# A change to a kernel

A Trainium2 kernel in raw Bass. Each change is traced through the code before it is run; then its result is given, and at the end why.

## The inputs

From the reference program:

~~~python
D_MODEL = 1024
BATCH = 1
SEQ = 512
DEPTH = 2
N_MIXERS = 2
N_A = (DEPTH + 1) // 2
N_B = DEPTH // 2
MLA_HEADS = 16
MLA_Q_RANK = 512
MLA_KV_RANK = 256
MLA_NOPE = 64
MLA_ROPE = 32
MLA_V = 64
MLA_IN = MLA_Q_RANK + MLA_KV_RANK + MLA_ROPE
DSA_HEADS = 16
DSA_KV_HEADS = 4
DSA_GROUP = DSA_HEADS // DSA_KV_HEADS
DSA_HEAD_DIM = 64
IDX_HEADS = 8
IDX_DIM = 64
TOPK_MAX = 256
DSA_IN = (DSA_HEADS * DSA_HEAD_DIM + 2 * DSA_KV_HEADS * DSA_HEAD_DIM
          + IDX_HEADS * IDX_DIM + IDX_DIM + IDX_HEADS)
MEM_LEN = 256
XA_HEADS = 4
XA_HEAD_DIM = D_MODEL // XA_HEADS
FFN_HIDDEN = -(-8 * D_MODEL // (3 * 256)) * 256
REL_BUCKETS = 32
REL_MAX_DIST = 128
Q_BLOCK = 128
ROPE_BASE = 10000.0
LN_EPS = 1e-5
RMS_EPS = 1e-6
ALPHA = (2 * DEPTH) ** 0.25
BETA = (8 * DEPTH) ** -0.25
gather_rows = jax.vmap(lambda table, idx: table[idx])
DEPTH_2 = 1
ATTN_W = D_MODEL // 2
N_ATTN_HEADS = 8
HEAD_DIM = ATTN_W // N_ATTN_HEADS
POOL_W = D_MODEL - ATTN_W
D_FF = 2816
CONV_W = 3
def setup_inputs(seed=0):
    out = dict(first_inputs(seed))
    for name, value in second_inputs(seed + 1).items():
        if name != "x":
            out[name + "_2"] = value
    return out
def setup_inputs(seed=0):
    import zlib
    import numpy as np
    out = dict(_drawn_inputs(seed))
    spreads = {}
    factors = {'mla_q_norm': 8.0,
     'mla_kv_norm': 8.0,
     'norm1_g_2': 8.0,
     'norm2_g_2': 8.0,
     'pool_scale_2': 3.237,
     'ffn_conv_b_2': 8.0,
     'final_g_2': 2.878}
    for name, (base, spread) in spreads.items():
        noise = np.random.default_rng([zlib.crc32(name.encode()), seed]).standard_normal(out[name].shape)
        drawn = base * np.exp(spread * noise) if base else spread * noise
        out[name] = __import__('jax').numpy.asarray(drawn.astype(out[name].dtype))
    for name, factor in factors.items():
        out[name] = (out[name] * factor).astype(out[name].dtype)
    return out
~~~

## The kernel

This version passes the check below. Parts that the changes do not touch are left out, as marked.

~~~python
from contextlib import ExitStack
import numpy as np
import concourse.bass as bass
from concourse import mybir
ALU = mybir.AluOpType
ACT = mybir.ActivationFunctionType
F32 = mybir.dt.float32
F32R = mybir.dt.float32r
BF16 = mybir.dt.bfloat16
I32 = mybir.dt.int32
P = 128
S, D, MEM = 512, 1024, 256
# ... lines 13 to 28 left out
UW = 2048
STAGES = [
# ... lines 31 to 36 left out
    ("fox_u", 2, 4), ("fox_f", 1, 1), ("fox_qk", 4, 8), ("fox_v", 2, 8), ("fox_pool", 1, 4), ("fox_o", 4, 8),
    ("ffn_in2", 22, 44), ("ffn_down2", 11, 0),
]
UNIT0, TILE0, UNITS, TILES = {}, {}, {}, {}
_u, _t = 0, 4
for _name, _nu, _nt in STAGES:
    UNIT0[_name], TILE0[_name], UNITS[_name], TILES[_name] = _u, _t, _nu, _nt
# ... lines 44 to 46 left out
LOADED = []
for _name, _nu, _ in STAGES:
    for _ in range(_nu):
        LOADED.append((LOADED[-2] if len(LOADED) > 1 else 0) + 16 * LOADS.get(_name, 2))
STEP0 = {"mla": 4, "xa0": 68, "dsa": 84, "xa1": 148, "fox": 164}
FILLS = ["x0", "mla_o", "ln0", "xa0_o", "dsa_o", "ln3", "xa1_o", "fox_o"]
# ... lines 53 to 115 left out
def build_program(nc, A, consts, out):
    ctx = ExitStack()
    with ctx:
# ... lines 119 to 132 left out
        RAW = keep("RAW", [P, 2, UW])
        WH = keep("WH", [P, 2, UW], F32R)
        WL = keep("WL", [P, 2, UW], F32R)
# ... lines 136 to 254 left out
        w_loaded = [sem("w_loaded0"), sem("w_loaded1")]
        slot_cleared = sem("slot_cleared")
        w_hi = sem("w_hi")
        w_split = sem("w_split")
        tile_ready = sem("tile_ready")
# ... lines 260 to 308 left out
        keys_padded = sem("keys_padded")
# ... lines 310 to 391 left out
        EVEN0 = {"mla_o": 1, "fox_o": 1 + HEADS // 2}
        W_HALF = [slice(0, UW // 2), slice(UW // 2, UW)]
        SHARED = {"ln1": UNIT0["xa_o0"] + 5, "ln2": UNIT0["ffn_down0"] + 12,
                  "ln4": UNIT0["xa_o1"] + 5, "ln5": UNIT0["ffn_down1"] + 12}
# ... lines 396 to 398 left out
        def f32(ap):
            return ap.bitcast(F32)
# ... lines 401 to 452 left out
        SOURCES = {
# ... lines 454 to 456 left out
            "fox_qk": wide(fox_w, 0), "fox_v": wide(fox_w, 1024), "fox_f": narrow(fox_w, 1536, P),
            "fox_u": wide(fox_w, 1544), "fox_pool": pool_w, "fox_o": wide(A["w_out_2"][0], 0),
# ... lines 459 to 467 left out
        def _(sp):
# ... lines 469 to 477 left out
            def load(name, i, j):
                u0 = UNIT0[name]
                slot = (u0 + j) % 2
                src = SOURCES[name] if name in SOURCES else None
                if not (isinstance(i, int) and u0 + i < 2):
                    sp.wait_ge(w_split, i + (u0 - 1))
                parts = src(i, RAW[:, slot, :])
                for dst, part in parts:
                    sp.dma_start(dst, part).then_inc(w_loaded[slot], 16)
# ... lines 487 to 567 left out
        def split_hi(act, u, par, wait):
            act.wait_ge(w_loaded[par], wait[2])
            if wait[0] is not None:
                act.wait_ge(wait[0], wait[1])
            nc.scalar.activation(WH[:, par, :], RAW[:, par, :], ACT.Copy).then_inc(w_hi, 1)
        def split_lo(dve, u, par):
            dve.wait_ge(w_hi, u + 1)
            nc.vector.tensor_tensor(WL[:, par, :], RAW[:, par, :], f32(WH[:, par, :]),
                                    ALU.subtract).then_inc(w_split, 1)
        def next_hi(act, name, i, j, used, count):
            u = UNIT0[name] + 2
            if isinstance(i, int) and u + i >= N_UNITS:
                return
            par = (UNIT0[name] + j) % 2
            loads = LOADED[u + i] if isinstance(i, int) else (i - j) * 16 + LOADED[u + j]
            split_hi(act, u + i, par, (used, count, loads))
        def next_lo(dve, name, i, j):
            u = UNIT0[name] + 2
            if isinstance(i, int) and u + i >= N_UNITS:
                return
            split_lo(dve, u + i, (UNIT0[name] + j) % 2)
        @block.tensor
        def _(pe):
# ... lines 591 to 609 left out
            def wcols(slot, n, k0, k1, nch=DC):
                return [(WH[:, slot, c * n + k0:c * n + k1], WL[:, slot, c * n + k0:c * n + k1]) for c in range(nch)]
            def xpairs(hi=XH, lo=XL, nch=DC, c0=0):
                return [(hi[:, c0 + c, :], lo[:, c0 + c, :]) for c in range(nch)]
            def wait_unit(name, i):
                pe.wait_ge(w_split, i + (UNIT0[name] + 1))
            def wide_stage(name, xs, fill=None, order=range(DC), behind=None, halves=False, amid=None):
                def first():
                    wait_unit(name, 0)
                    slot = UNIT0[name] % 2
# ... lines 620 to 629 left out
                def unit(i, j):
                    wait_unit(name, i)
                    slot = (UNIT0[name] + j) % 2
# ... lines 633 to 678 left out
            def in_halves(name, xs, fill, amid=None):
                t = TILE0[name]
                slots = [(UNIT0[name] + u) % 2 for u in range(2)]
# ... lines 682 to 800 left out
            slot = UNIT0["mla_in"] % 2
            wait_unit("mla_in", 0)
            for c in range(DC):
                pe.wait_ge(x_split, FILL0["x0"] + max(c, 1) + 1)
                for k in range(2):
                    w = slice(256 * c + P * k, 256 * c + P * k + P)
                    ops = [(a[:, slot, w], b[:, c, :]) for a, b in ((WH, XH), (WH, XL), (WL, XH))]
# ... lines 808 to 815 left out
            def down_tiles(i, first, n):
                wait_unit("mla_in", i)
                for k in range(n):
                    t = t0 + first + k
                    tile_start(t)
                    w = wcols((UNIT0["mla_in"] + i) % 2, P * n, P * k, P * k + P)
# ... lines 822 to 827 left out
            def up_keys_values(i):
                wait_unit("mla_ukv", i)
                slot = (UNIT0["mla_ukv"] + i) % 2
# ... lines 831 to 858 left out
            for i in range(4):
                wait_unit("mla_uq", i)
                slot = (UNIT0["mla_uq"] + i) % 2
# ... lines 862 to 893 left out
            def cross_attention(layer, stage):
# ... lines 895 to 897 left out
                def unit(first):
                    def one(i, j):
                        v = i + first
                        wait_unit(name, v)
                        slot = (UNIT0[name] + j) % 2
# ... lines 903 to 943 left out
            def down_stage(f):
                name = f"ffn_down{f}"
                def unit(i, j, first, last):
                    wait_unit(name, i)
                    pe.wait_ge(hid_split, i * 2 + (FC * f + 2))
                    slot = (UNIT0[name] + j) % 2
                    for n in (6, 7, 0, 1, 2, 3, 4, 5) if first else range(DC):
# ... lines 951 to 953 left out
                        for c in range(2):
                            x = i * 2 + c
                            w = [h[:, slot, D * c + P * n:D * c + P * n + P] for h in (WH, WL)]
# ... lines 957 to 984 left out
            slot = UNIT0["dsa_ki"] % 2
# ... lines 986 to 1008 left out
            for i in range(4):
                wait_unit("dsa_q", i)
                slot = (UNIT0["dsa_q"] + i) % 2
# ... lines 1012 to 1029 left out
            slot = UNIT0["dsa_k"] % 2
# ... lines 1031 to 1035 left out
            row_tiles(TILE0["dsa_v"], wcols(UNIT0["dsa_v"] % 2, 256, 0, 256), 256)
# ... lines 1037 to 1042 left out
            def bias_group(kb, kg2, par):
                n = NQ - kb
                done = sum(4 * (NQ - b) for b in range(kb))
                pe.wait_ge(bias_free, kg2 * 2 * n + (BIAS_CREDIT + done + (par - 1) * n))
                for k in range(8):
                    by_act = kb < 3 and k % 4 == 0
                    if by_act:
                        pe.wait_ge(steps_act, kg2 * 4 + (8 * kb + 2 * par + k // 4 + 1))
                    elif kb < 3:
                        pe.wait_ge(steps_dve, kg2 * 12 + (24 * kb + 6 * par + k - k // 4))
                    else:
                        pe.wait_ge(steps_dve, kg2 * 16 + (72 + 8 * par + k + 1))
                    for qb in range(kb, NQ):
                        for part in range(3):
                            mm = nc.tensor.matmul(bank[4 * par + qb][:, 64 * k:64 * k + 64],
# ... lines 1058 to 1060 left out
            for kb in range(NQ):
                with pe.Fori(0, 2) as kg2:
                    for par in range(2):
                        bias_group(kb, kg2, par)
# ... lines 1065 to 1078 left out
            pe.wait_ge(keys_padded, 2)
# ... lines 1080 to 1087 left out
            slot = UNIT0["fox_f"] % 2
# ... lines 1089 to 1092 left out
            for i in range(2):
                wait_unit("fox_v", i)
                row_tiles(TILE0["fox_v"] + 4 * i, wcols((UNIT0["fox_v"] + i) % 2, 256, 0, 256), 256)
            wait_unit("fox_pool", 0)
            slot = UNIT0["fox_pool"] % 2
            for g in range(4):
                t = TILE0["fox_pool"] + g
                tile_start(t)
                pe.wait_ge(pool_split, g + 1)
                three(bank[t % 4][:, :], [(WH[:, slot, P * g:P * g + P], WL[:, slot, P * g:P * g + P])],
                      [(PLH[:, g, :], PLL[:, g, :])]).then_inc(tile_ready, 1)
            pe.wait_ge(tile_free, TILE0["fox_o"])
            pe.wait_ge(gates_set, 4)
            pe.wait_ge(gates_in, 16 * 6)
            pe.wait_ge(keys_padded, 4)
# ... lines 1108 to 1114 left out
            attention("fox", 1, 8, fox_logits, head_av("fox", pair_of_heads(VF)), o_split("fox_o", FILL0["fox_o"] + 4),
                      not_staged)
            wide_stage("fox_o", xpairs(), "fox_o", (4, 5, 6, 7, 0, 1, 2, 3))
# ... lines 1118 to 1143 left out
        def _(act):
# ... lines 1145 to 1150 left out
            split_hi(act, 0, 0, (None, 0, LOADED[0]))
# ... lines 1152 to 1155 left out
            split_hi(act, 1, 1, (None, 0, LOADED[1]))
            def after_unit(name, i, j, tiles_through):
                next_hi(act, name, i, j, tile_ready, tiles_through)
            t0 = TILE0["mla_in"]
            def down_out(i, first, dsts):
# ... lines 1161 to 1163 left out
                after_unit("mla_in", i, i, t0 + first + len(dsts))
# ... lines 1165 to 1202 left out
            after_unit("mla_ukv", 0, 0, TILE0["mla_ukv"] + 8)
# ... lines 1204 to 1207 left out
            after_unit("mla_ukv", 1, 1, TILE0["mla_ukv"] + 16)
            for i in range(4):
# ... lines 1210 to 1214 left out
                after_unit("mla_uq", i, i, TILE0["mla_uq"] + 3 * i + 3)
# ... lines 1216 to 1255 left out
            def wide_units(name, per_unit, pairs=None):
                def unit(i, j):
                    per_unit(i, j)
                    after_unit(name, i, j, i * 2 + (TILE0[name] + 2))
# ... lines 1260 to 1262 left out
            def proj_and_memory(stage, layer):
                for i in range(4):
# ... lines 1265 to 1269 left out
                    after_unit(stage, i, i, TILE0[stage] + 2 * i + 2)
# ... lines 1271 to 1347 left out
            def cross_attention(layer, stage):
                proj_and_memory(stage, layer)
                name = f"xa_kv{layer}"
                def kv(first):
                    def unit(i, j):
# ... lines 1353 to 1361 left out
                        after_unit(name, v, j, v * 2 + (TILE0[name] + 2))
# ... lines 1363 to 1382 left out
                for i in range(4):
                    if i in (0, 3):
                        mod_load(MOD_N * layer + i // 3)
                    after_unit(f"xa_o{layer}", i, i, TILE0[f"xa_o{layer}"] + 2 * i + 2)
                half_ln(f"ln{3 * layer + 1}")
            def hidden(f):
                name = f"ffn_in{f}"
                def unit(i, j):
# ... lines 1391 to 1395 left out
                    if early:
                        after_unit(name, i, j, t + 2)
# ... lines 1398 to 1412 left out
                    if f < 2 and not early:
                        after_unit(name, i, j, t + 2)
                    act.wait_ge(tile_free, t + 2)
                    copy(HH[:, bass.ds(i, 1), :], HF[:, j, :]).then_inc(hid_hi, 1)
                    if f == 2 and not early:
                        after_unit(name, i, j, t + 2)
# ... lines 1419 to 1433 left out
            for i in range(2):
                after_unit("dsa_qi", i, i, TILE0["dsa_qi"] + 2 * i + 2)
# ... lines 1436 to 1447 left out
            after_unit("dsa_ki", 0, 0, t + 3)
            for i in range(4):
# ... lines 1450 to 1459 left out
                after_unit("dsa_q", i, i, TILE0["dsa_q"] + 2 * i + 2)
# ... lines 1461 to 1464 left out
            after_unit("dsa_k", 0, 0, TILE0["dsa_k"] + 2)
# ... lines 1466 to 1486 left out
            def bias_out(kb, kg2, par):
                act.wait_ge(step_used, kg2 * 16 + (32 * kb + 8 * par + 8 + 8))
                for qb in range(kb, NQ):
                    src = bank[4 * par + qb][:, :].rearrange("q (k h) -> q h k", h=HEADS)
                    k0 = kg2 * 64 + (32 * par + P * kb + BOFF[qb])
                    copy(BI[:, :, bass.ds(k0, 32)], src).then_inc(bias_free, 1)
            steps(0, 0, (0, 4))
            act.wait_ge(scores_moved, 1)
            for n in range(1, 12):
                steps(n // 4, n % 4, (0, 4))
                bias_out((n - 1) // 4, (n - 1) % 4 // 2, (n - 1) % 2)
            bias_out(2, 1, 1)
            with act.Fori(0, 2) as kg2:
                for par in range(2):
                    bias_out(3, kg2, par)
            def o_copy(g, hh):
                r = head_rows(hh)
                copy(QD[r, hh // 2, :], bank[6 + hh % 2][r, :]).then_inc(o_copied, 1)
            act.sem_inc(o_copied, 2)
            attention("dsa", 1, 16, None, o_copy)
            for c in range(DC):
                act.wait_ge(o_copied, 2 + HEADS)
                if c == 0:
                    act.wait_ge(av_done, STEP0["dsa"] + 64)
                copy(XH[:, c, :], QD[:, c, :]).then_inc(x_hi, 1)
            after_unit("dsa_v", 0, 0, TILE0["dsa_v"] + 4)
            cross_attention(1, "dsa_o")
            hidden(1)
            def rms(name, ready, var_bank, gain, offset, hi, before=None):
                norm(name, ready, var_bank, lambda c: gain[:, c:c + 1],
                     None if offset is None else (lambda c: offset[:, c:c + 1]), False, hi, XT, before=before)
            next_hi(act, "ffn_down1", 10, 10, y_ready, 2 * DC)
            for h in range(2):
                half_squared_by_act("ln5", h)
            half_deviation("ln5", 0)
            half_shift("ln5", 0)
            half_deviation("ln5", 1)
            half_shift("ln5", 1, range(2))
            half_deviation("rms1", 0)
            act.wait_ge(mod_out, 4)
            half_shift("rms1", 0)
            half_shift("ln5", 1, range(2, DC))
            half_deviation("rms1", 1)
            half_shift("rms1", 1)
            for i in range(2):
                after_unit("fox_u", i, i, TILE0["fox_u"] + 2 * i + 2)
                for k in range(2):
                    t = TILE0["fox_u"] + 2 * i + k
                    act.wait_ge(tile_ready, t + 1)
                    copy(UF[:, 2 * i + k, :], bank[t % 4][:, :]).then_inc(tile_free, 1)
            t = TILE0["fox_f"]
            act.wait_ge(tile_ready, t + 1)
            act.wait_ge(gate_in, 16)
            nc.scalar.activation(FG[:, 0, :], bank[t % 4][:, :], ACT.Identity, bias=BF[:, 0:1]).then_inc(tile_free, 1)
            act.wait_ge(tile_free, t + 1)
            nc.scalar.activation(FG[:, 1, :], FG[:, 0, :], ACT.Abs).then_inc(f_act, 1)
            act.wait_ge(f_act, 1)
            nc.scalar.activation(FG[:, 1, :], FG[:, 1, :], ACT.Exp, scale=-1.0).then_inc(f_act, 1)
            act.wait_ge(f_act, 2)
            nc.scalar.activation(FG[:, 1, :], FG[:, 1, :], ACT.Ln, bias=EPS[:, 2:3]).then_inc(f_act, 1)
            after_unit("fox_f", 0, 0, t + 1)
            for i in range(4):
                for k in range(2):
                    t = TILE0["fox_qk"] + 2 * i + k
                    act.wait_ge(tile_ready, t + 1)
                    if i < 2:
                        copy(QF[:, 2 * i + k, :], bank[t % 4][:, :]).then_inc(tile_free, 1)
                    else:
                        copy(QF[0:64, 2 * i + k, :], bank[t % 4][0:64, :])
                        copy(KO[64:128, 2 * i + k - 4, :], bank[t % 4][64:128, :]).then_inc(tile_free, 1)
                after_unit("fox_qk", i, i, TILE0["fox_qk"] + 2 * i + 2)
                act.wait_ge(pool_dve, POOL_DONE[i])
                copy(PLH[:, i, :], PW[:, 0, :]).then_inc(pool_hi, 1)
            for i in range(2):
                for k in range(NQ):
# ... lines 1562 to 1568 stand in the diff
                sc = COLS["pool_scale"] + g
                nc.scalar.activation(UF[:, g, :], bank[t % 4][:, :], ACT.Copy, scale=COL[:, sc:sc + 1]).then_inc(tile_free, 1)
# ... lines 1571 to 1577 stand in the diff
                nc.scalar.activation(SQ2[c // 4][:, c % 4, :], XT[:, c, :], ACT.Square).then_inc(gate_squared, 1)
            for i in range(4):
                gate_square(2 * i)
                if i < 3:
                    after_unit("fox_o", i, i, TILE0["fox_o"] + 2 * i + 2)
                    gate_square(2 * i + 1)
            for h in range(2):
                if h == 0:
                    act.wait_ge(half_in, 5)
                else:
                    act.wait_ge(tile_free, TILE0["fox_o"] + DC)
                nc.scalar.activation(half_square(DC - 1, h), XT[:, DC - 1, HALF[h]], ACT.Square).then_inc(gate_squared, 1)
            for h in range(2):
                half_deviation("rms2", h)
                half_shift("rms2", h)
            hidden(2)
            final = COLS["final"]
            def end_gain(c):
                nc.scalar.activation(GX[:, c, :], XT[:, c, :], ACT.Copy,
                                     scale=COL[:, final + c:final + c + 1]).then_inc(gained_act, 1)
            for c in range(DC):
                act.wait_ge(y_free, DC * 2 + c + 1)
                nc.scalar.activation(SQT[:, c, :], XT[:, c, :], ACT.Square).then_inc(end_squared, 1)
                if c in (1, 3, 5, 6):
                    end_gain(c)
            act.wait_ge(end_var, 1)
            nc.scalar.activation(RS[:, :], bank[4][:, 0:NQ], ACT.Ln, bias=EPS[:, 1:2]).then_inc(end_std, 1)
            act.wait_ge(end_std, 1)
            nc.scalar.activation(RI[:, :], RS[:, :], ACT.Exp, scale=-0.5).then_inc(end_std, 1)
            act.wait_ge(end_std, 2)
            for b, right in ((0, 0), (2, 0), (1, 1), (3, 1)):
                act.wait_ge(f_mm, NQ * right + b + 1)
                src = bank[5 + b if b < NQ - 1 else 0] if right else bank[b]
                nc.scalar.activation(ON[:, b, S * right:S * right + S], src[:, :], ACT.Copy,
                                     scale=RI[:, b:b + 1]).then_inc(out_act, 1)
            for n, b in enumerate((1, 3)):
                act.wait_ge(out_act, 3 + n)
                act.dma_start(out[0, P * b:P * b + P, S:D], ON[:, b, S:D]).then_inc(stored, 16)
        @block.vector
        def _(dve):
            for s in (max_done, negmax_done, rsum_done, probs_ready):
                dve.sem_inc(s, 4)
            dve.sem_inc(even_split, 1)
            nc.vector.memset(VR[:, :, :], 0.0).then_inc(cols_done, 1)
            for k, value in enumerate((LN_EPS, RMS_EPS, 1.0)):
                nc.vector.memset(EPS[:, k:k + 1], value).then_inc(eps_done, 1)
            nc.vector.memset(BF[:, :], 0.0).then_inc(eps_done, 1)
            split_lo(dve, 0, 0)
            for c in range(DC):
                dve.wait_ge(x_upper, c + 1)
                nc.vector.tensor_tensor(XL[:, c, :], bank[c][:, :], f32(XH[:, c, :]), ALU.subtract).then_inc(x_split, 1)
            split_lo(dve, 1, 1)
            two_pi = 2.0 * np.pi
            c1 = float(np.float32(6.28125))
            rest = np.array(two_pi - c1, np.float32).view(np.uint32) & np.uint32(0xFFFFF000)
            c2 = float(rest.view(np.float32))
            c3 = float(np.float32(two_pi - c1 - c2))
            magic = float(1.5 * 2 ** 23)
            edge = 3.1415925
            n = [0]
            def link(ins):
                n[0] += 1
                ins.then_inc(trig, 1)
                dve.wait_ge(trig, n[0])
            dve.wait_ge(pos_in, 16)
            dve.wait_ge(small_in, 32)
            link(nc.vector.tensor_copy(TRN[:, :], POSI[:, :]))
            link(nc.vector.tensor_scalar(ANG[:, :], TRN[:, :], KC[:, K_FREQ:K_FREQ + 1], None, ALU.mult))
            for k in range(2):
# ... lines 1647 to 1655 left out
                if k == 0:
                    next_lo(dve, "mla_in", 0, 0)
# ... lines 1658 to 1672 left out
            def rank_lows(cs, count):
                for n, c in enumerate(cs):
                    dve.wait_ge(c_affine, count + 2 * n + 2)
                    nc.vector.tensor_tensor(CL[:, c, :], CR[:, c, :], f32(CH[:, c, :]), ALU.subtract).then_inc(c_split, 1)
# ... lines 1677 to 1684 left out
            for i in range(1, 3):
                next_lo(dve, "mla_in", i, i)
            normalise_rank(1, (4, 5), 0)
            rank_lows((4, 5), 2)
            next_lo(dve, "mla_in", 3, 3)
            dve.wait_ge(trig_act, 1)
            rope(0)
            next_lo(dve, "mla_ukv", 0, 0)
            normalise_rank(0, (0, 1, 2, 3), 3)
            rank_lows((0, 1, 2, 3), 10)
            next_lo(dve, "mla_ukv", 1, 1)
            for i in range(4):
                rope(i + 1)
                next_lo(dve, "mla_uq", i, i)
# ... lines 1699 to 1747 left out
            def o_lo(fill, hi0):
                def out_tile(g, k):
                    dve.wait_ge(x_hi, hi0 + k + 1)
                    nc.vector.tensor_tensor(XL[:, k, :], bank[4 + k % 4][:, :], f32(XH[:, k, :]),
                                            ALU.subtract).then_inc(x_split, 1)
                return out_tile
            def head_lo(fill, hi0):
                def out_tile(g, hh):
# ... lines 1756 to 1760 left out
                    nc.vector.tensor_tensor(XL[r, pair, :], bank[6 + hh % 2][r, :], f32(XH[r, pair, :]),
                                            ALU.subtract).then_inc(x_split if hh % 2 else even_split, 1)
# ... lines 1763 to 1766 left out
            def proj_units(stage, gain=None, split_last=True, between=None):
                def unit(i, j):
                    for k in range(2):
# ... lines 1770 to 1773 left out
                        if stage in ("xa_o0", "xa_o1", "fox_o") and (i, k) == (3, 1):
# ... lines 1775 to 1792 left out
                    if split_last or not (isinstance(i, int) and i == 3):
                        next_lo(dve, stage, i, j)
# ... lines 1795 to 1798 left out
            def norm(name, src, mean_bank, ready, last_lo=None):
                k = NORM_I[name]
                if mean_bank is not None:
                    dve.wait_ge(mean_ready, k + 1)
                    for c in range(DC):
                        dve.wait_ge(*ready(c))
                        nc.vector.tensor_tensor(ZB[:, c, :], ZB[:, c, :], mean_bank[:, :], ALU.subtract).then_inc(centred, 1)
# ... lines 1806 to 1809 left out
            def half_centre(name, ready, h):
                dve.wait_ge(half_mean, CENTRED[name, h] + 1)
                for c in range(DC):
                    dve.wait_ge(*ready(c))
                    z = ZB[:, c, HALF[h]]
                    nc.vector.tensor_tensor(z, z, bank[4 + 2 * h][:, HALF[h]], ALU.subtract).then_inc(half_centred, 1)
            def shared_lo(name):
                u, cols = SHARED[name], W_HALF[0]
                dve.wait_ge(w_hi, u + 1)
                dve.wait_ge(w_part, SHARED_N[name])
                nc.vector.tensor_tensor(WL[:, u % 2, cols], RAW[:, u % 2, cols], f32(WH[:, u % 2, cols]),
                                        ALU.subtract).then_inc(w_split, 1)
# ... lines 1822 to 1824 left out
            def half_low(name, h, src, c):
                dve.wait_ge(half_hi, 8 * SPLIT[name, h] + c + 1)
                nc.vector.tensor_tensor(XL[:, c, HALF[h]], src[:, c, HALF[h]], f32(XH[:, c, HALF[h]]),
                                        ALU.subtract).then_inc(half_split, 1)
# ... lines 1829 to 1846 left out
            def low(fill, src, c):
                dve.wait_ge(x_hi, c + (x_hi0(fill) + 1))
                tile = bass.ds(c, 1)
                nc.vector.tensor_tensor(XL[:, tile, :], src[:, tile, :], f32(XH[:, tile, :]),
                                        ALU.subtract).then_inc(x_split, 1)
# ... lines 1852 to 1877 left out
            def cross_attention(layer, stage):
                def memory_lows(i):
                    for n in range(4) if i == 2 else ():
                        dve.wait_ge(m_hi, 4 * layer + n + 1)
                        nc.vector.tensor_tensor(ML[:, 2 * n:2 * n + 2, :],
                                                bank[4 + n][:, :].rearrange("p (c m) -> p c m", m=MEM),
                                                f32(MH[:, 2 * n:2 * n + 2, :]), ALU.subtract).then_inc(m_split, 1)
                def first_lows():
                    for v in range(3):
                        next_lo(dve, f"xa_kv{layer}", v, v % 2)
                ln_proj(3 * layer, stage, memory_lows, first_lows)
                for v in range(3, 8):
                    next_lo(dve, f"xa_kv{layer}", v, v % 2)
                    for c in KV_CHUNKS[v]:
                        low(f"ln{3 * layer}", XT, c)
                by_pairs(dve, 4, lambda i, j: next_lo(dve, f"xa_q{layer}", i, j))
# ... lines 1894 to 1905 left out
            def hidden(f):
                name = f"ffn_in{f}"
                def unit(i, j):
# ... lines 1909 to 1911 left out
                    if early:
                        next_lo(dve, name, i, j)
# ... lines 1914 to 1931 left out
                    if f < 2 and not early:
                        next_lo(dve, name, i, j)
                    dve.wait_ge(hid_hi, i + (FC * f + 1))
                    nc.vector.tensor_tensor(HL[:, bass.ds(i, 1), :], HF[:, j, :], f32(HH[:, bass.ds(i, 1), :]),
                                            ALU.subtract).then_inc(hid_split, 1)
                    if f == 2 and not early:
                        next_lo(dve, name, i, j)
# ... lines 1939 to 1944 left out
                next_lo(dve, down, 0, 0)
                with dve.Fori(0, 4) as pair:
                    for j in range(2):
                        next_lo(dve, down, pair * 2 + (1 + j), 1 + j)
                opening = UNIT0[down] + 11
                for c in range(DC):
# ... lines 1951 to 1956 left out
                    elif f < 2:
                        nc.vector.scalar_tensor_tensor(out=ZB[:, c, :], in0=XT[:, c, :], scalar=ALPHA, in1=bank[c][:, :],
                                                       op0=ALU.mult, op1=ALU.add).then_inc(y_free, 1)
                        if c < 4:
                            cols = slice(UW // 4 * c, UW // 4 * c + UW // 4)
                            dve.wait_ge(w_hi, opening + 1)
                            ins = nc.vector.tensor_tensor(WL[:, opening % 2, cols], RAW[:, opening % 2, cols],
                                                          f32(WH[:, opening % 2, cols]), ALU.subtract)
                            if c == 3:
                                ins.then_inc(w_split, 1)
# ... lines 1967 to 1977 left out
            for i in range(2):
                next_lo(dve, "dsa_qi", i, i)
            next_lo(dve, "dsa_ki", 0, 0)
# ... lines 1981 to 2018 left out
            nc.vector.tensor_scalar(PQ[:, :], PK[:, :], KC[:, K_THR:K_THR + 1], None, ALU.subtract).then_inc(offsets_done, 1)
# ... lines 2020 to 2052 left out
            for h in range(2):
                nc.vector.memset(K_D[64 - 64 * h:128 - 64 * h, h, :], 0.0).then_inc(keys_padded, 1)
# ... lines 2055 to 2057 left out
            dve.wait_ge(w_split, UNIT0["dsa_v"] + 2)
            next_lo(dve, "dsa_v", 0, 0)
            cross_attention(1, "dsa_o")
            hidden(1)
            def mod_gains():
                mod_columns(1)
                dve.wait_ge(mod_out, 2)
                for gain, sc, g in ((G1, 8, "norm1"), (G2, 32, "norm2")):
                    nc.vector.scalar_tensor_tensor(out=gain[:, :], in0=MODC[:, sc:sc + 8], scalar=1.0,
                                                   in1=COL[:, COLS[g]:COLS[g] + 8], op0=ALU.add,
                                                   op1=ALU.mult).then_inc(mod_out, 1)
            def x_square(h, c):
                dve.wait_ge(half_affine, affine_step("ln5", h, c))
                x = XT[:, c, HALF[h]]
                nc.vector.tensor_tensor(half_square(c, h), x, x, ALU.mult).then_inc(x_squared["dve"], 1)
            half_centres("ln5", lambda c: (y_free, DC + c + 1), mod_gains)
            for h in range(2):
                dve.wait_ge(half_std, 2 * RANK["ln5", h] + 2)
                for c in range(DC):
                    half_scale("ln5", h, ZB, c)
                if h == 0:
                    for c in X_SQUARES["dve"]:
                        x_square(0, c)
            half_finish("rms1", 0, XT, ZB)
            for c in X_SQUARES["dve"]:
                x_square(1, c)
            half_finish("rms1", 1, XT, ZB)
            for i in range(2):
                next_lo(dve, "fox_u", i, i)
            next_lo(dve, "fox_f", 0, 0)
            dve.wait_ge(tile_free, TILE0["fox_f"] + 1)
            dve.wait_ge(f_act, 3)
            nc.vector.scalar_tensor_tensor(out=FG[:, 2, :], in0=FG[:, 0, :], scalar=0.0, in1=FG[:, 1, :],
                                           op0=ALU.min, op1=ALU.subtract).then_inc(f_dve, 1)
            dve.wait_ge(f_dve, 1)
            nc.vector.memset(FG[:, 1, :], 1.0).then_inc(f_dve, 1)
            dve.wait_ge(f_dve, 2)
            nc.vector.tensor_tensor_scan(FG[:, 3, :], FG[:, 1, :], FG[:, 2, :], 0.0, ALU.mult, ALU.add).then_inc(f_dve, 2)
            n_pool = [0]
            def pool(ins):
                n_pool[0] += 1
                ins.then_inc(pool_dve, 1)
                dve.wait_ge(pool_dve, n_pool[0])
            for g, w in enumerate(WINDOWS):
                u = UF[:, g, :]
                dve.wait_ge(tile_free, TILE0["fox_u"] + g + 1)
                if g:
                    dve.wait_ge(pool_hi, g)
                src = u
                for d in range(g + 1):
                    dst = PW[:, 1 + d % 2, :]
                    s = 1 << d
                    pool(nc.vector.tensor_copy(dst[:, 0:s], src[:, 0:s]))
                    pool(nc.vector.tensor_tensor(dst[:, s:S], src[:, s:S], src[:, 0:S - s], ALU.add))
                    src = dst
                pool(nc.vector.tensor_tensor(PW[:, 0, 0:16], src[:, 0:16], KC[:, K_CNT + 16 * g:K_CNT + 16 * g + 16], ALU.mult))
                nc.vector.tensor_tensor(PW[:, 0, 0:16], PW[:, 0, 0:16], u[:, 0:16], ALU.subtract)
                pool(nc.vector.scalar_tensor_tensor(out=PW[:, 0, 16:S], in0=src[:, 16:S], scalar=1.0 / w, in1=u[:, 16:S],
                                                    op0=ALU.mult, op1=ALU.subtract))
                dve.wait_ge(pool_hi, g + 1)
                nc.vector.tensor_tensor(PLL[:, g, :], PW[:, 0, :], f32(PLH[:, g, :]), ALU.subtract).then_inc(pool_split, 1)
                next_lo(dve, "fox_qk", g, g)
            heads = slice(0, FOXH)
            dve.wait_ge(f_dve, 4)
            nc.vector.tensor_scalar(FG[heads, 0, :], FG[heads, 3, :], 8.0, None, ALU.mult).then_inc(f_dve, 1)
            for k in range(3):
                dve.wait_ge(f_dve, 5 + 2 * k)
                nc.vector.tensor_copy(F3[heads, 0, k, :], FG[heads, k, :]).then_inc(f_dve, 1)
                dve.wait_ge(f_dve, 6 + 2 * k)
                if k < 2:
# ... lines 2128 to 2139 stand in the diff
            for h, cols in enumerate(W_HALF):
                if h == 0:
                    dve.wait_ge(w_upper, 1)
                else:
                    dve.wait_ge(w_hi, u + 1)
                ins = nc.vector.tensor_tensor(WL[:, u % 2, cols], RAW[:, u % 2, cols], f32(WH[:, u % 2, cols]), ALU.subtract)
                if h:
                    ins.then_inc(w_split, 1)
                half_finish("rms2", h, XT, ZB)
            hidden(2)
            dve.wait_ge(end_std, 2)
            for b, right in ((1, 0), (3, 0), (0, 1), (2, 1)):
                dve.wait_ge(f_mm, NQ * right + b + 1)
                nc.vector.tensor_scalar(ON[:, b, S * right:S * right + S], bank[5 + b if right else b][:, :], RI[:, b:b + 1],
                                        None, ALU.mult).then_inc(out_dve, 1)
        @block.gpsimd
        def _(pool):
            nc.gpsimd.memset(RAW[:, 1, DC * P:], 0.0).then_inc(slot_cleared, 1)
            pool.dma_start(POSI[:, :], A["positions"].broadcast_to((P, S))).then_inc(pos_in, 16)
            pool.wait_ge(cols_done, 1)
            ROWS = [(0, COLS["ln_g"], A["ln_g"].rearrange("a b (c p) -> (a b c) p", p=P)),
                    (0, COLS["ln_b"], A["ln_b"].rearrange("a b (c p) -> (a b c) p", p=P)),
                    (0, COLS["q_norm"], A["mla_q_norm"].rearrange("a (c p) -> (a c) p", p=P)),
                    (0, COLS["kv_norm"], A["mla_kv_norm"].rearrange("a (c p) -> (a c) p", p=P)),
                    (0, COLS["norm1"], A["norm1_g_2"].rearrange("a (c p) -> (a c) p", p=P)),
                    (0, COLS["norm2"], A["norm2_g_2"].rearrange("a (c p) -> (a c) p", p=P)),
                    (0, COLS["final"], A["final_g_2"].rearrange("(c p) -> c p", p=P)),
                    (1, COLS["pool_scale"], A["pool_scale_2"].rearrange("a (c p) -> (a c) p", p=P)),
                    (1, COLS["conv_b"], A["ffn_conv_b_2"].rearrange("a (c p) -> (a c) p", p=P)),
                    (1, COLS["mod_b"], A["mod_b_2"].rearrange("a (c p) -> (a c) p", p=P)),
                    (1, COLS["c"], A["c_2"].rearrange("a (c p) -> (a c) p", p=P)),
                    (2, COLS["conv_w0"], A["ffn_conv_w_2"][0, 0:1].rearrange("a (c p) -> (a c) p", p=P)),
                    (2, COLS["conv_w1"], A["ffn_conv_w_2"][0, 1:2].rearrange("a (c p) -> (a c) p", p=P)),
                    (3, COLS["conv_w2"], A["ffn_conv_w_2"][0, 2:3].rearrange("a (c p) -> (a c) p", p=P))]
            for k, col, src in ROWS:
                p0 = col - P * k
                pool.dma_start(VR[p0:p0 + src.shape[0], k, :], src).then_inc(rows_in, 16)
            pool.wait_ge(eps_done, 4)
            pool.dma_start(BF[0:FOXH, :], A["b_f_2"].rearrange("a h -> h a")).then_inc(gate_in, 16)
            for c in range(DC):
                pool.wait_ge(x_split, FILL0["x0"] + c + 1)
                nc.gpsimd.tensor_tensor(XT[:, c, :], f32(XH[:, c, :]), f32(XL[:, c, :]), ALU.add).then_inc(x_kept, 1)
            def mean_sum(idx, tile):
                for c in range(1, MEAN_TILES[idx]):
                    pool.wait_ge(*tile(c))
                    if c > 1:
                        pool.wait_ge(z_summed, SUMMED[idx] - MEAN_TILES[idx] + c)
                    nc.gpsimd.tensor_tensor(ZS[:, :], ZB[:, 0, :] if c == 1 else ZS[:, :], ZB[:, c, :],
                                            ALU.add).then_inc(z_summed, 1)
            def half_highs(name, h, src):
                for c in range(DC):
                    pool.wait_ge(half_affine, affine_step(name, h, c))
                    nc.gpsimd.tensor_copy(XH[:, c, HALF[h]], src[:, c, HALF[h]]).then_inc(half_hi, 1)
            def shared_lo(name):
                u, cols = SHARED[name], W_HALF[1]
                pool.wait_ge(w_hi, u + 1)
                nc.gpsimd.tensor_tensor(WL[:, u % 2, cols], RAW[:, u % 2, cols], f32(WH[:, u % 2, cols]),
                                        ALU.subtract).then_inc(w_part, 1)
            def proj_sum(idx, stage):
                mean_sum(idx, lambda c: (tile_free, TILE0[stage] + c + 1))
            def down_sum(idx, f):
                mean_sum(idx, lambda c: (y_free, DC * f + c + 1))
            def cross_attention(layer):
                name = f"xa{layer}"
                pool.dma_start(MN[:, :, :], A["mem"][0].rearrange("(b p) d -> p b d", p=P)).then_inc(mem_in, 16)
                proj_sum(3 * layer, ("mla_o", "dsa_o")[layer])
                k = NORM_I[f"ln{3 * layer}"]
                pool.wait_ge(mean_ready, k + 1)
                for c in range(1, DC):
                    pool.wait_ge(squared, 8 * k + c + 1)
# ... lines 2210 to 2234 left out
            def rel(ins):
                n_rel[0] += 1
                ins.then_inc(rel_step, 1)
                pool.wait_ge(rel_step, n_rel[0])
            rel(nc.gpsimd.tensor_copy(PK[:, :], PI[:, :]))
            quarter = [slice(BUCKETS * j, BUCKETS * j + BUCKETS) for j in range(4)]
            for j in range(4):
                rel(nc.gpsimd.tensor_copy(PKE[quarter[j], 0, :], PK[quarter[j], :].rearrange("p (s j) -> p j s", j=4)[:, j, :]))
            rel(nc.gpsimd.tensor_scalar(PKE[:, 1, :], PKE[:, 0, :], -1.0, 0.5, ALU.mult, ALU.add))
            rel(nc.gpsimd.tensor_tensor(DW[:, 0, 0, :], RB[:, 0, :], RB[:, 1, :], ALU.subtract))
            rel(nc.gpsimd.tensor_tensor(DW[:, 1, 0, :], DW[:, 0, 0, :], RB[:, 2, :], ALU.add))
            rel(nc.gpsimd.tensor_scalar(DW[:, 1, 0, :], DW[:, 1, 0, :], 0.5, None, ALU.mult))
            for v in range(2):
                for k in range(3):
                    rel(nc.gpsimd.tensor_copy(DB[:, v, k, :], DW[:, v, k, :]))
                    rel(nc.gpsimd.tensor_tensor(DW[:, v, k + 1, :], DW[:, v, k, :], DB[:, v, k, :], ALU.subtract))
                rel(nc.gpsimd.memset(DE[:, v, :, :], 0.0))
                for j in range(4):
                    rel(nc.gpsimd.tensor_copy(DE[quarter[j], v, :, HEADS * j:HEADS * j + HEADS], DB[quarter[j], v, :, :]))
            for name, n in (("dsa_q", 4), ("dsa_k", 1)):
                for i in range(n):
                    u = UNIT0[name] + i + 2
                    pool.wait_ge(w_split, u)
                    pool.wait_ge(w_hi, u + 1)
                    nc.gpsimd.tensor_tensor(WL[:, u % 2, :], RAW[:, u % 2, :], f32(WH[:, u % 2, :]),
                                            ALU.subtract).then_inc(w_split, 1)
            pool.wait_ge(tile_ready, TILE0["dsa_v"] + 4)
            rel(nc.gpsimd.tensor_copy(PKS[:, :, :], PKE[:, :, :]))
            rel(nc.gpsimd.tensor_copy(DEL[:, :, :, :], DE[:, :, :, :]))
            assert n_rel[0] == REL_N
            def mask(qb):
                return MK[:, BOFF[qb]:BOFF[qb] + P * qb + P]
            pool.wait_ge(masked_step, NQ)
            for qb in range(1, NQ):
                nc.gpsimd.tensor_tensor(mask(qb), mask(qb), cm(qb), ALU.add).then_inc(masked_step, 1)
            pool.wait_ge(masked_step, 2 * NQ - 1)
            pool.wait_ge(bias_free, BIAS_CREDIT + 40)
            def dsa_group(g):
                for i in range(16):
                    hh, qb = divmod(i, 4)
                    w = P * qb + P
                    pool.wait_ge(max_done, g * 16 + (STEP0["dsa"] + i - 1))
                    cols = slice(BOFF[qb], BOFF[qb] + w)
                    nc.gpsimd.tensor_tensor(BB[:, i % 2, 0:w], BI[:, bass.ds(g * 4 + hh, 1), cols], MK[:, cols],
                                            ALU.add).then_inc(bias_staged, 1)
            with pool.Fori(0, 4) as g:
                dsa_group(g)
            pool.wait_ge(av_done, STEP0["dsa"] + 64)
            cross_attention(1)
            down_sum(5, 1)
            shared_lo("ln5")
            for h in range(2):
                for c in X_SQUARES["pool"]:
                    pool.wait_ge(half_affine, affine_step("ln5", h, c))
                    x = XT[:, c, HALF[h]]
                    nc.gpsimd.tensor_tensor(half_square(c, h), x, x, ALU.mult).then_inc(x_squared["pool"], 1)
                half_highs("rms1", h, ZB)
            pool.wait_ge(y_free, 2 * DC)
            for g in (GQ, GK):
                nc.gpsimd.memset(g[:, :, :], 0.0).then_inc(gates_set, 1)
            pool.wait_ge(gates_set, 2)
            for g in (GQ, GK):
                nc.gpsimd.memset(g[0:6, :, :], 1.0).then_inc(gates_set, 1)
            nc.gpsimd.memset(KO[0:64, :, :], 0.0).then_inc(keys_padded, 1)
            pool.wait_ge(half_split, 8 * SPLIT["rms1", 1] + 8)
            nc.gpsimd.memset(QF[64:128, 4:8, :], 0.0).then_inc(keys_padded, 1)
            pool.wait_ge(gates_set, 4)
            pool.wait_ge(f_dve, 11)
# ... lines 2303 to 2308 stand in the diff
                    pool.wait_ge(gate_summed, c - 1)
                nc.gpsimd.tensor_tensor(ZS[:, :], SQ2[0][:, 0, :] if c == 1 else ZS[:, :], SQ2[c // 4][:, c % 4, :],
                                        ALU.add).then_inc(gate_summed, 1)
            u = UNIT0["fox_o"] + 5
            pool.wait_ge(w_loaded[u % 2], LOADED[u])
            pool.wait_ge(tile_ready, TILE0["fox_o"] + DC)
            pool.wait_ge(w_hi, u)
            for cols, done in zip(W_HALF, (w_upper, w_hi)):
                nc.gpsimd.tensor_copy(WH[:, u % 2, cols], RAW[:, u % 2, cols]).then_inc(done, 1)
            for h in range(2):
                half_highs("rms2", h, ZB)
            for c in range(1, DC - 1):
                pool.wait_ge(end_squared, c + 1)
                if c > 1:
                    pool.wait_ge(end_summed, c - 1)
                nc.gpsimd.tensor_tensor(ZS[:, :], SQT[:, 0, :] if c == 1 else ZS[:, :], SQT[:, c, :],
                                        ALU.add).then_inc(end_summed, 1)
_INS = ["x", "mem", "positions", "rel_bias", "mla_w_in", "mla_q_norm", "mla_w_uq", "mla_kv_norm", "mla_w_ukv", "mla_w_o",
        "dsa_w_in", "dsa_w_o", "xa_w_q", "xa_w_kv", "xa_w_o", "ffn_w_in", "ffn_w_down", "ln_g", "ln_b", "c_2", "mod_w_2",
        "mod_b_2", "norm1_g_2", "norm2_g_2", "w_in_2", "b_f_2", "pool_w_2", "pool_scale_2", "w_out_2", "ffn_up_2",
        "ffn_conv_w_2", "ffn_conv_b_2", "ffn_down_2", "final_g_2"]
def kernel(**inputs):
    import concourse.bacc as bacc
    from concourse.bass_utils import run_bass_kernel_spmd
    nc = bacc.Bacc("TRN2", target_bir_lowering=False, num_devices=1)
    arrays, A = {}, {}
    for name in _INS:
        a = np.ascontiguousarray(inputs[name])
        arrays[f"in_{name}"] = a
        A[name] = nc.dram_tensor(f"in_{name}", a.shape, mybir.dt.from_np(a.dtype), kind="ExternalInput").ap()
    k = shape_constants()
    arrays["in_shape_constants"] = k
    consts = nc.dram_tensor("in_shape_constants", k.shape, F32, kind="ExternalInput").ap()
    out = nc.dram_tensor("out", (1, S, D), F32, kind="ExternalOutput").ap()
    build_program(nc, A, consts, out)
    r = run_bass_kernel_spmd(nc, [arrays], core_ids=[0])
    return r.results[0]["out"]
~~~

## The check

Each version is built for the chip and then run in the instruction-level simulator with its race detector on. The run must end, and the outputs must be finite and agree with the reference within bounds. A version can fail by a data race, a semaphore race, a deadlock, NaN or inf, wrong values, a read of memory that it has not written, or a refusal by the build. The simulator fills memory that was never written with NaN and refuses most reads of bytes that still belong to an earlier tile. The race detector takes semaphore waits and drains, with what follows from them, as order. Queue order serves between TensorE's matmuls and transposes, except in the row-tile case below; on another engine it does not order a compute instruction's write after an earlier compute instruction's read, whatever the distance. It also counts as data races, when nothing orders them, two engines on one PSUM bank and 32-partition quadrant, reads included; two matmuls from different row tiles of one tiling mode into one bank and quadrant; and two Pool instructions in which different Q7 cores both read or both write the same 16 partitions, the cores being counted from each operand's start partition. A wait on an engine's compute instruction covers its earlier compute instructions. Most reads of SBUF or PSUM bytes last written under another tensor's name are refused, padding included.

## Change 1, to the kernel above

~~~diff
--- before.py
+++ after.py
@@ -1562,7 +1562,8 @@
                     t = TILE0["fox_v"] + 4 * i + k
                     act.wait_ge(tile_ready, t + 1)
                     copy(VF[:, k, 256 * i:256 * i + 256], bank[t % 4][:, 0:256]).then_inc(tile_free, 1)
-                after_unit("fox_v", i, i, TILE0["fox_v"] + 4 * i + 4)
+                if i == 0:
+                    after_unit("fox_v", i, i, TILE0["fox_v"] + 4 * i + 4)
             for g in range(4):
                 t = TILE0["fox_pool"] + g
                 act.wait_ge(tile_ready, t + 1)
@@ -1571,7 +1572,6 @@
             for g in range(4):
                 act.wait_ge(tile_free, TILE0["fox_pool"] + g + 1)
                 copy(XH[:, 4 + g, :], UF[:, g, :]).then_inc(x_hi, 1)
-            after_unit("fox_pool", 0, 0, TILE0["fox_pool"] + 4)
             attention("fox", 1, 8, None, head_hi)
             def gate_square(c):
                 act.wait_ge(tile_free, TILE0["fox_o"] + c + 1)
@@ -2128,12 +2128,10 @@
                     nc.vector.tensor_tensor(FG[heads, k + 1, :], FG[heads, k, :], F3[heads, 0, k, :],
                                             ALU.subtract).then_inc(f_dve, 1)
             nc.vector.tensor_scalar(F3[heads, 1, :, :], F3[heads, 0, :, :], -1.0, None, ALU.mult).then_inc(f_dve, 1)
-            for i in range(2):
-                next_lo(dve, "fox_v", i, i)
+            next_lo(dve, "fox_v", 0, 0)
             for g in range(4):
                 dve.wait_ge(x_hi, x_hi0("fox_o") + g + 1)
                 nc.vector.tensor_tensor(XL[:, 4 + g, :], UF[:, g, :], f32(XH[:, 4 + g, :]), ALU.subtract).then_inc(x_split, 1)
-            next_lo(dve, "fox_pool", 0, 0)
             attention("fox", 1, 8, 0.125, lambda g, i: cm(i % 4), head_lo("fox_o", x_hi0("fox_o") + 4))
             proj_units("fox_o", gain=16, split_last=False)
             u = UNIT0["fox_o"] + 5
@@ -2303,6 +2301,17 @@
             for k in range(3):
                 for sign, dst in ((0, GQ[k:k + 1, :, :]), (1, GK[3 + k:4 + k, :, :])):
                     pool.dma_start(dst, F3[0:FOXH, sign, k, :]).then_inc(gates_in, 16)
+            u = UNIT0["fox_o"]
+            pool.wait_ge(keys_padded, 4)
+            pool.wait_ge(tile_ready, TILE0["fox_pool"] + 4)
+            pool.wait_ge(w_hi, u)
+            pool.wait_ge(w_split, u)
+            for k in range(2):
+                par = (u + k) % 2
+                pool.wait_ge(w_loaded[par], LOADED[u + k])
+                nc.gpsimd.tensor_copy(WH[:, par, :], RAW[:, par, :]).then_inc(w_hi, 1)
+                pool.wait_ge(w_hi, u + k + 1)
+                nc.gpsimd.tensor_tensor(WL[:, par, :], RAW[:, par, :], f32(WH[:, par, :]), ALU.subtract).then_inc(w_split, 1)
             for c in range(1, DC - 1):
                 pool.wait_ge(gate_squared, c + 1)
                 if c > 1:
~~~

### Trace

1. The hunks in order.
   - ACT, `fox_v` loop: `after_unit("fox_v", i, ...)` now runs for i=0 only.
   - ACT: `after_unit("fox_pool", 0, ...)` is removed. Both touch WH, RAW, `w_hi`, `w_loaded` and `tile_ready`.
   - DVE: `next_lo` for `fox_v` 1 and for `fox_pool` 0 is removed (WL, `w_hi`, `w_split`).
   - Pool: a new block with `u = UNIT0["fox_o"]` makes two full copies RAW to WH and two subtracts into WL, and increments `w_hi` and `w_split`.

2. Unit arithmetic. Let O = `UNIT0["fox_o"]`. STAGES gives `fox_v` two units and `fox_pool` one, so `fox_v` is O-3 and O-2, and `fox_pool` is O-1. `next_hi` adds 2: `fox_v` 0 gives O-1, `fox_v` 1 gives O, and `fox_pool` 0 gives O+1. The removed work is exactly units O and O+1, and the Pool block covers k=0 (O) and k=1 (O+1). The totals are unchanged: `w_hi` and `w_split` still rise once per unit.

3. Can the Pool block start? `w_hi >= O` needs highs through O-1, and ACT makes O-1 at `fox_v` 0. `w_split >= O` needs the low of O-1, which is DVE's kept `next_lo(dve, "fox_v", 0, 0)`. `tile_ready >= TILE0["fox_pool"] + 4` needs PE through `wait_unit("fox_pool", 0)`, that is `w_split >= O`, which is met. The SP load of O waits for `w_split >= O-1`, and that of O+1 for `w_split >= O`. Both are reachable. Among PE's next waits, `gates_in >= 96` and `keys_padded >= 4` depend on DMAs and memsets ahead of the block. No cycle appears here.

4. Are the old contents of WH/WL free? Slot O%2 held unit O-2 (`fox_v` 1) and the other slot held O-1 (`fox_pool`). PE read both before its last `fox_pool` matmul, and that increment is awaited. The Trainium skill states that matmuls complete in program order. The earlier ACT and DVE writes are covered by `w_hi >= O` and `w_split >= O`. RAW is covered by `w_loaded[par] >= LOADED[u + k]`. This closes.

5. Is the Pool read of WH after the Pool write ordered? `pool.wait_ge(w_hi, u + k + 1)` sits between them. For k=0 it asks for O+1. Another increment past O would have to be ACT's next high, that of O+2, which is at `after_unit("fox_o", 0, ...)` and waits for `tile_ready >= TILE0["fox_o"] + 2`. PE needs `w_split >= O+1` for that, so the low of O is already done. The k=0 wait has one source. The operands are SBUF F32/F32R on all 128 partitions, with no PSUM, so Pool may use them.

6. Did the removed DVE waits protect XL? The removed `w_hi >= O+1` implied that `fox_v` was finished. The XL[4+g] write still waits for `x_hi`. ACT raises that after `tile_free` of `fox_pool` tile g, which follows `tile_ready` of that tile and so PE's `fox_v` matmuls. XH has the same chain. This closes.

7. k=1: the wait is `w_hi >= O+2`. Which increments can meet it? Before it `w_hi` is O+1. Pool's own copy of O+1 raises it to O+2. ACT's high of O+2 also increments `w_hi`; the question is whether that must come after Pool's copy. ACT's chain at i=0 is as follows.
   - `gate_square(0)` waits for `tile_free >= TILE0["fox_o"] + 1`.
   - `after_unit` waits for `tile_ready >= TILE0["fox_o"] + 2` and `w_loaded >= LOADED[O+2]`.
   - SP's load of O+2 has i=2 and waits for `w_split >= 2 + (O-1) = O+1`.
   - The two tiles come from unit 0, whose wait in `first()` is `wait_unit(name, 0)`, `w_split >= O+1`.

   Every printed link reaches back to Pool's low of O, none to its high of O+1. Once Pool has raised `w_split` to O+1, ACT's increment is unordered with Pool's copy of O+1 and with its wait. Either increment can take `w_hi` to O+2.

8. Does `w_split` have the same hole? DVE's `next_lo(dve, "fox_o", 0, 0)` makes the low of O+2 after `w_hi >= O+3`. That count needs both Pool's high of O+1 and ACT's high of O+2, but not Pool's low of O+1. Pool's low of O+1 and DVE's low of O+2 are therefore unordered. PE's `wait_unit("fox_o", 1)` asks for `w_split >= O+2`, which DVE's increment could satisfy while WL of O+1 is still unwritten. SP's load of O+3 waits for the same O+2 and could overwrite RAW under Pool's subtract. The earlier handover from Pool back to DVE carries `dve.wait_ge(w_split, UNIT0["dsa_v"] + 2)`; the new one has no such wait.

9. Could a hidden edge close step 7? Part of `wide_stage` and of `proj_units` is left out. In print, `first()` takes one slot and waits for unit 0 only, and `unit(i, j)` waits for its own unit. One unit is two tiles, by `i * 2 + (TILE0[name] + 2)`. Unit 1 is therefore not needed for `TILE0["fox_o"] + 2`. Printed fox attention setup waits on nothing raised after the Pool block. In time, Pool runs its four operations while attention runs, so it would normally be far ahead and the values right. That is duration, not a semaphore edge.

10. Later places. Pool's gate sums wait for `gate_squared`, which comes after `fox_o` tiles, and ZS is unaffected. The unit O+5 block waits for `w_hi >= O+5`, and the total is still right. Nothing new there.

11. Weighing. Deadlock, build refusal and unwritten reads are not indicated. The first fault met is Pool's `w_hi >= O+2` wait, which ACT's increment for O+2 can also meet, followed by PE's `w_split >= O+2` wait with Pool and DVE as unordered sources. The data hazards on WL and RAW follow from these counts. A semaphore race is forecast; the remaining doubt is an edge in the omitted lines.

Verdict before the run: it fails with a semaphore race (chance of passing: 14 in 100).

### Result

The version failed with a semaphore race.

~~~text
SemaphoreRace: Activation (I-15548) increments semaphore 103:w_hi from 137 to 138 and is not ordered after Pool (I-20690)'s wait for it >= 137, which can be met by Pool (I-20688) (incremented it to 137) and also by this update: on hardware the wait may pass after either.
~~~

## Trying a fix

Step 7 found it: 137 is UNIT0["fox_o"] + 2, Pool's k=1 `w_hi` wait, and Activation's 137-to-138 update is its high of unit O+2. That high must follow Pool's low of O+1, which also closes step 8's `w_split` hole.

~~~diff
--- before.py
+++ after.py
@@ -1574,4 +1574,5 @@
                 copy(XH[:, 4 + g, :], UF[:, g, :]).then_inc(x_hi, 1)
             attention("fox", 1, 8, None, head_hi)
+            act.wait_ge(w_split, UNIT0["fox_o"] + 2)
             def gate_square(c):
                 act.wait_ge(tile_free, TILE0["fox_o"] + c + 1)
~~~

Only Pool's second subtract can bring `w_split` to O+2, because DVE's low of O+2 needs ACT's later high. Both ACT's `w_hi` increment and DVE's `w_split` increment then follow Pool's work. Pool's block needs nothing that ACT does after attention, so no cycle appears. What remains is a hazard in left-out lines, or one that the first error hid; neither is indicated in print. Chance of passing: 88 in 100.

The patched version passed the check.

The pass confirms that this one wait closes the reported race, and no second message appeared; the patched version was not run on a chip. It is a cure: Pool keeps units O and O+1. It orders one thing more than needed: standing before `gate_square(0)`, the wait also holds back that square, which does not need it. By the code, a place directly before `after_unit` at i=0 would serve as well; that was not run. For the reported race alone it would be enough that ACT's high follows Pool's second copy, the increment that the wait counted; it is the `w_split` hole that asks for Pool's low of O+1.

## Why change 1 failed

The rule behind the message is this: a later increment that could also meet the wait must be ordered after it, or after the increments that the wait counted. ACT's was tied to the k=0 trip alone. Before the change ACT raised `w_hi` for all these units itself, and DVE raised `w_split`, so neither count had two engines adding to it at this point.

On a chip the missing edge is real, but ACT would have to get through attention while Pool is still at its second copy. Harm was not run and stays unclear.

The trace in hindsight. The forecast was right, and step 7 decided it. Step 5's clearing of the k=0 wait holds, since ACT's increment needs the later low of O.

Step 9 rested on left-out parts of `wide_stage` and `proj_units`; the result settles that no hidden edge orders ACT's increment after Pool's wait. Step 8's `w_split` hole was not reported, so no run shows it. The patched version does not have it: ACT's high of O+2 waits for Pool's low of O+1, and DVE's low of O+2 waits for that high.

To carry over. When units of a shared counting semaphore move to another engine in a loop, check for each wait inside the loop whether an increment already made in an earlier trip lets the next engine add its own count. Where the added count could also meet the wait, that is safe only if it is ordered after the wait, or after the increments that the wait counted. Check the handover back to the old engine the same way.
